# A change to a kernel

A Trainium2 kernel in Tile. Each change is traced through the code before it is run; then its result is given, and at the end why.

## The inputs

From the reference program:

~~~python
D_MODEL = 1024
BATCH = 1
SEQ = 256
DEPTH = 1
SB_WIDTH = D_MODEL // 2
SB_HEAD_DIM = 64
SB_HEADS = SB_WIDTH // SB_HEAD_DIM
SB_BLOCK = 128
HGRN_WIDTH = D_MODEL // 2
HGRN_HEAD_DIM = 128
HGRN_HEADS = HGRN_WIDTH // HGRN_HEAD_DIM
HGRN_CHUNK = 64
N_EXPERTS = 32
TOP_K = 4
D_FF = D_MODEL
SWIGLU_ALPHA = 1.702
SWIGLU_LIMIT = 7.0
EXPERT_BLOCK = 128
DEEPNORM_ALPHA = (2 * DEPTH) ** 0.25
DEEPNORM_BETA = (8 * DEPTH) ** -0.25
LN_EPS = 1e-5
RMS_EPS = 1e-6
IN_SPLITS = (SB_WIDTH, SB_WIDTH, SB_WIDTH, HGRN_WIDTH, HGRN_WIDTH, HGRN_WIDTH, HGRN_WIDTH, D_MODEL, D_MODEL)
IN_WIDTH = sum(IN_SPLITS)
GRID_W = 64
HEAD_DIM = 64
NA_HEADS = D_MODEL // 256
NA_WIDTH = NA_HEADS * HEAD_DIM
NA_KR_MAX = 8
NA_KC = 16
MLA_HEADS = D_MODEL // 128
MLA_NOPE = 64
MLA_ROPE = 32
MLA_V = 64
MLA_Q_RANK = 384
MLA_KV_RANK = 256
MLA_WIDTH = MLA_HEADS * MLA_V
ROPE_THETA = 10000.0
Q_BLOCK = 128
CONV_WIDTH = D_MODEL // 4
CONV_K = 3
D_MIX = NA_WIDTH + MLA_WIDTH + CONV_WIDTH
EPS = 1e-6
def setup_inputs(seed=0):
    out = dict(first_inputs(seed))
    for name, value in second_inputs(seed + 1).items():
        if name != "x":
            out[name + "_2"] = value
    return out
def setup_inputs(seed=0):
    import zlib
    import numpy as np
    out = dict(_drawn_inputs(seed))
    spreads = {}
    factors = {'hgrn_lb_logits': 8.0,
     'hgrn_norm_g': 6.514,
     'router_b': 6.779,
     'expert_b_up': 8.0,
     'expert_b_down': 8.0,
     'norm1_g_2': 3.602,
     'norm2_g_2': 3.8,
     'na_q_g_2': 8.0,
     'na_k_g_2': 8.0,
     'na_rpb_2': 8.0,
     'mla_q_a_g_2': 8.0,
     'mla_kv_a_g_2': 4.115,
     'mla_qn_g_2': 8.0,
     'mla_kn_g_2': 8.0,
     'mla_qr_g_2': 8.0,
     'mla_kr_g_2': 8.0,
     'conv_b_2': 64.0,
     'out_norm_g_2': 3.978}
    for name, (base, spread) in spreads.items():
        noise = np.random.default_rng([zlib.crc32(name.encode()), seed]).standard_normal(out[name].shape)
        drawn = base * np.exp(spread * noise) if base else spread * noise
        out[name] = __import__('jax').numpy.asarray(drawn.astype(out[name].dtype))
    for name, factor in factors.items():
        out[name] = (out[name] * factor).astype(out[name].dtype)
    return out
~~~

## The kernel

This version passes the check below. Parts that the changes do not touch are left out, as marked.

~~~python
import math
from contextlib import ExitStack, contextmanager
import numpy as np
import concourse.bass as bass
import concourse.tile as tile
from concourse import mybir
from concourse._compat import with_exitstack
F32 = mybir.dt.float32
F32R = mybir.dt.float32r
I32 = mybir.dt.int32
AF = mybir.ActivationFunctionType
OP = mybir.AluOpType
PSUM = bass.MemoryType.PSUM
P = 128
T = 256
D = 1024
NW = 6
NW2 = 5
ALPHA = 2.0 ** 0.25
BIG = 1.0e30
NL = 7
NE = 32
CAP = 64
def _const_blocks():
# ... lines 25 to 33 left out
        same = (s >> l) == (t >> l)
# ... lines 35 to 48 left out
    out, at, off = [], {}, 0
    for k, v in b.items():
        v = np.asarray(v, np.float32)
        out.append(v)
        at[k] = (off, v.shape[1])
        off += v.shape[1]
    return np.ascontiguousarray(np.concatenate(out, 1)), at
CONSTS, CAT = _const_blocks()
NSMALL = CAT["smask"][0]
_COLS = [("hng", 4), ("c", 8), ("n1g", 8), ("n2g", 8), ("naq", 1), ("nak", 1), ("qag", 3), ("kvag", 2), ("qcat", 1),
         ("kcat", 1), ("convw", 6), ("convb", 2), ("ong", 8), ("bada", 48), ("l1g", 8), ("l1b", 8)]
# ... lines 60 to 64 left out
def pack_cols(I):
# ... lines 66 to 71 left out
    cols = [c(I["hgrn_norm_g"]), c(I["c_2"]), c(I["norm1_g_2"]), c(I["norm2_g_2"]), rows(nq, nq), rows(nk, nk),
            c(I["mla_q_a_g_2"]), c(I["mla_kv_a_g_2"]), rows(I["mla_qn_g_2"], np.ones(32, np.float32)),
            rows(I["mla_kn_g_2"], np.ones(32, np.float32)), c(I["conv_w_2"]), c(I["conv_b_2"]), c(I["out_norm_g_2"]),
            c(I["b_ada_2"]), c(I["ln1_g"]), c(I["ln1_b"])]
# ... lines 76 to 84 left out
def rsqrt(nc, dst, ms, eps, t, scale=1.0):
    nc.vector.tensor_scalar(t, ms, scale, eps, op0=OP.mult, op1=OP.add)
    nc.scalar.activation(dst, t, AF.Ln)
    nc.scalar.activation(dst, dst, AF.Exp, scale=-0.5)
# ... lines 89 to 91 left out
def split(nc, pool, src, tag, hi_eng="act", lo_eng="dve"):
    hi = pool.tile(list(src.shape), F32R, name=tag + "h")
    lo = pool.tile(list(src.shape), F32R, name=tag + "l")
    split_into(nc, hi, lo, src, hi_eng, lo_eng)
    return hi, lo
def split_into(nc, hi, lo, src, hi_eng="act", lo_eng="dve"):
    if hi_eng == "act":
        nc.scalar.activation(hi, src, AF.Copy)
    elif hi_eng == "dve":
        nc.vector.tensor_copy(hi, src)
    else:
        nc.gpsimd.tensor_copy(hi, src)
    e = nc.vector if lo_eng == "dve" else nc.gpsimd
    e.tensor_tensor(lo, src, hi, op=OP.subtract)
# ... lines 106 to 110 left out
def after(tc, *insts):
    with ExitStack() as ctx:
        for i in insts:
            ctx.enter_context(tc.issue_after(i.ins))
        yield
def setup(ctx, tc, A):
    nc = tc.nc
    E = Env()
    E.nc, E.tc = nc, tc
    E.w2, E.turn = None, 0
    E.w = ctx.enter_context(tc.tile_pool(name="w", bufs=NW))
    E.c = ctx.enter_context(tc.tile_pool(name="c", bufs=1))
    nc.scalar.preload_act_table_set("natural_log_exp_and_others")
    E.ident = E.c.tile([P, P], F32, name="ident")
    nc.sync.dma_start(E.ident, A["consts"][:, 0:P])
    E.cols = E.c.tile([P, NCOL], F32, name="cols")
    nc.sync.dma_start(E.cols, A["cols"])
    return E
def colv(E, name, i=0, n=1, r=slice(None)):
    o = COL[name][0] + i
    return E.cols[r, o:o + n]
# ... lines 132 to 151 left out
def row_bcast(E, pool, src, n, name, **kw):
    t = pool.tile([P, n], F32, name=name, **kw)
    E.nc.sync.dma_start(t, bass.AP(tensor=src.tensor, offset=src.offset, ap=[[0, P], [1, n]]))
    return t
class LayerNorm:
    def __init__(self, E, tm):
        self.E, self.tm = E, tm
# ... lines 159 to 161 left out
            self.E.nc.vector.bn_stats(self.st[:, a, i], h[:, a, i * 256:(i + 1) * 256])
    def scales(self):
        nc, tm = self.E.nc, self.tm
        mv = tm.tile([P, 2, 2], F32, name="lnmv", bufs=1)
        rs = tm.tile([P, 2, 2], F32, name="lnrs", bufs=1)
# ... lines 167 to 177 stand in the diff
        sp2 = ctx.enter_context(tc.tile_pool(name="asp", bufs=2))
        tm = ctx.enter_context(tc.tile_pool(name="atm", bufs=2))
        pp = ctx.enter_context(tc.tile_pool(name="aps", bufs=2, space=PSUM))
        ectx = ctx.enter_context(ExitStack())
        ae = ectx.enter_context(tc.tile_pool(name="ae", bufs=1))
# ... lines 183 to 188 left out
        for c in range(0, 8, 2):
            ps = pp.tile([P, 2, T], F32, name="one")
            for j in range(2):
                for a in range(2):
                    nc.tensor.transpose(ps[:, j, a * P:(a + 1) * P], x[:, a, (c + j) * P:(c + j + 1) * P], E.ident)
            split_into(nc, xTh[:, c:c + 2], xTl[:, c:c + 2], ps)
        def proj_t(col):
            w = wsplit(win[:, col:col + 256])
            ps = pp.tile([P, 2, T], F32, name="pj")
# ... lines 198 to 201 left out
        def proj_n(col):
            w = wsplit(win[:, col:col + 256])
            ps = pp.tile([P, 2, T], F32, name="pj")
# ... lines 205 to 209 left out
        def sigm(e, ps):
            nc.scalar.activation(e, ps, AF.Exp, scale=-1.0)
            nc.vector.tensor_scalar(e, e, 2.0 ** 62, None, op0=OP.min)
            nc.scalar.activation(e, e, AF.Ln, bias=1.0)
            nc.scalar.activation(e, e, AF.Exp, scale=-1.0)
# ... lines 215 to 218 left out
        nc.sync.dma_start(lbr, bass.AP(tensor=A["hgrn_lb_logits"].tensor, offset=A["hgrn_lb_logits"].offset,
# ... lines 220 to 255 left out
        def gate_f(i, ps):
            cs = slice(i * 256, (i + 1) * 256)
            e = tm.tile([P, 2, T], F32, name="sg")
            sigm(e, ps)
            bc = lambda r: r[:, None, cs].to_broadcast([P, 2, 256])
            nc.vector.tensor_tensor(e, e, bc(oml), op=OP.mult)
            nc.vector.tensor_tensor(f[:, :, cs], e, bc(lb), op=OP.add)
            g = tm.tile([P, 2, T], F32, name="g", bufs=1)
            nc.scalar.activation(g, f[:, :, cs], AF.Ln)
            split_into(nc, gh[:, :, cs], gl[:, :, cs], g)
            nc.vector.tensor_scalar(f[:, :, cs], f[:, :, cs], -1.0, 1.0, op0=OP.mult, op1=OP.add)
        def silu_q(i, ps):
            e = tm.tile([P, 2, T], F32, name="sg")
            sigm(e, ps)
            nc.vector.tensor_tensor(qT[:, 2 * i:2 * i + 2], ps, e, op=OP.mult)
        def turn_k():
            for h in range(0, 4, 2):
                ps = pp.tile([P, 2, T], F32, name="one")
                for j in range(2):
                    for a in range(2):
                        nc.tensor.transpose(ps[:, j, a * P:(a + 1) * P], f[:, a, (h + j) * P:(h + j + 1) * P], E.ident)
                nc.scalar.activation(kT[:, h:h + 2], ps, AF.Copy)
        def copy_n(dst, i, ps):
            nc.scalar.activation(dst[:, :, i * 256:(i + 1) * 256], ps, AF.Copy)
        EX, SC, RS = {}, {}, {}
        def hg_e(h):
            hs = slice(h * P, (h + 1) * P)
            ex = ae.tile([P, 8, T], F32, name="ex", bufs=2)
            for a in range(2):
                lv = lev0 if a == 0 else lev1
                for n in range(2):
                    ps = pp.tile([P, 4, P], F32, name="one")
# ... lines 288 to 304 left out
                ps = pp.tile([P, 8, P], F32, name="big")
# ... lines 306 to 313 left out
            ps = pp.tile([P, 512], F32, name="one")
# ... lines 315 to 319 left out
            po = pp.tile([P, 512], F32, name="one")
# ... lines 321 to 326 left out
        def hg_n(h):
            pr = pp.tile([P, 512], F32, name="one")
            nc.tensor.matmul(pr[:, :T], meanm, RS[h], start=True, stop=True)
            rs = tm.tile([P, T], F32, name="rs", bufs=1)
# ... lines 331 to 334 left out
            z = pp.tile([P, 2, 512], F32, name="big")
# ... lines 336 to 350 left out
        def st_l(hp):
            z, s_ = Z[hp], S[hp]
            for hh in range(2):
                nc.tensor.matmul(z[:, hh, 0:384], K["negtri"], s_[:, hh], start=False, stop=False,
                                 skip_group_check=True)
                nc.tensor.matmul(z[:, hh, P:256], negones, s_[:, hh, 256:384], start=False, stop=True,
                                 skip_group_check=True)
            for b in (0, 256):
                nc.vector.tensor_tensor(z[:, :, b:b + P], z[:, :, b:b + P],
                                        K["cap"][:, None, :].to_broadcast([P, 2, P]), op=OP.min)
            nc.scalar.activation(s_, z[:, :, :384], AF.Exp)
        def st_v(hp):
            u = S[hp]
            po = pp.tile([P, 512], F32, name="one")
            for hh in range(2):
                h = 2 * hp + hh
                r = slice(hh * 64, hh * 64 + 64)
                nc.tensor.matmul(po[r, :T], sv[:, 0, h * 64:h * 64 + 64], u[:, hh, 0:256], start=True, stop=False)
                nc.tensor.matmul(po[r, P:T], sv[:, 1, h * 64:h * 64 + 64], u[:, hh, 256:384], start=False, stop=True)
            split_into(nc, osh[:, hp], osl[:, hp], po[:, :T])
        M = Modulation(E, A, (0,), lambda n: tm.tile([P, 512], F32, name=n, tag="sg"))
# ... lines 372 to 385 left out
        nc.scalar.activation(skT[:, 0:2], proj_t(SK), AF.Copy)
# ... lines 387 to 389 left out
        nc.scalar.activation(skT[:, 2:4], proj_t(SK + 256), AF.Copy)
# ... lines 391 to 395 left out
        nc.scalar.activation(sqT[:, 0:2], proj_t(SQ), AF.Copy, scale=0.125)
# ... lines 397 to 399 left out
        nc.scalar.activation(sqT[:, 2:4], proj_t(SQ + 256), AF.Copy, scale=0.125)
# ... lines 401 to 411 left out
        def gate_g(i, ps):
            e = tm.tile([P, 2, T], F32, name="sg")
# ... lines 414 to 416 left out
            split_into(nc, ogh[:, c], ogl[:, c], ohT[:, c])
# ... lines 418 to 429 left out
        ectx.close()
        h1 = open_h1()
        al2 = ctx.enter_context(tc.tile_pool(name="al2", bufs=1))
        def mod_step(n=1):
            for _ in range(n):
                M.step_sum(al2, pp, "one")
# ... lines 436 to 441 left out
        def branch(name, oh, ol, i):
            w = wsplit(A[name][0][:, i * 512:(i + 1) * 512])
            pss = [pp.tile([P, 2, T], F32, name="pj") for _ in range(2)]
# ... lines 445 to 449 left out
        for i in range(2):
            for jj, ps in enumerate(branch("w_branch_sb", osh, osl, i)):
# ... lines 452 to 456 left out
        for i in range(2):
            ee = []
            for jj in range(2):
                e = tm.tile([P, 2, T], F32, name="sg")
                sigm(e, proj_t(GH + (2 * i + jj) * 256))
                ee.append(e)
                mod_step()
            if i == 0:
                x = unit(E, xsrc)
                ln = LayerNorm(E, tm)
            for jj, ps in enumerate(branch("w_branch_hgrn", ogh, ogl, i)):
                c = slice(i * 4 + 2 * jj, i * 4 + 2 * jj + 2)
                nc.vector.tensor_tensor(ee[jj], ps, ee[jj], op=OP.mult)
# ... lines 470 to 480 stand in the diff
                    ts = slice(a * P, (a + 1) * P)
# ... lines 482 to 492 stand in the diff
        ps = pp.tile([P, 2, T], F32, name=tag)
        for j in range(2):
            for a in range(2):
                nc.tensor.transpose(ps[:, j, a * P:(a + 1) * P], src[:, a, (c + j) * P:(c + j + 1) * P], E.ident)
        copy(dst, c, ps)
class Experts:
    def __init__(self, E, A, pool):
        nc = E.nc
        self.E, self.A, self.wup, self.wdn = E, A, A["expert_w_up"][0], A["expert_w_down"][0]
        self.up_u, self.dn_u = {}, {}
# ... lines 503 to 508 stand in the diff
        nc.sync.dma_start(self.bdn, A["expert_b_down"][0])
        rc = pool.tile([P, 2 * P], F32, name="rc")
        o = CAT["slt"][0]
        nc.sync.dma_start(rc[:, :P], A["consts"][:, o:o + P])
        nc.gpsimd.memset(rc[:, P:], 1.0)
# ... lines 514 to 558 stand in the diff
    def bc(t):
# ... lines 560 to 576 stand in the diff
    nc.vector.tensor_tensor(eq, eq, cur, op=OP.mult)
    nc.vector.tensor_tensor(sel, gt, eq, op=OP.add)
    gates, pos = R.gates, R.pos
    ps = pp.tile([P, 3, NE], F32, name="t")
    nc.tensor.matmul(ps[:, 0], X.slt, sel[:, 0], start=True, stop=False)
    nc.tensor.matmul(ps[:, 1], X.ones, sel[:, 0], start=False, stop=False)
    nc.tensor.matmul(ps[:, 1], X.slt, sel[:, 1], start=False, stop=False)
    nc.tensor.matmul(ps[:, 2], X.ones, sel[:, 0], start=False, stop=False)
    nc.tensor.matmul(ps[:, 2], X.ones, sel[:, 1], start=False, stop=True)
    nc.vector.tensor_tensor(gates, lg, bc(m8[:, :, 0:1]), op=OP.subtract)
# ... lines 587 to 590 left out
    nc.vector.tensor_reduce(cnt, gates, op=OP.add, axis=mybir.AxisListType.X)
    nc.vector.reciprocal(cnt, cnt)
    nc.vector.tensor_tensor(gates, gates, bc(cnt), op=OP.mult)
    over = rp.tile([P, 2, NE], F32, name="over")
    mc = rp.tile([P, 1], F32, name="mc")
    flag = rp.tile([P, 1], I32, name="flag")
    nc.vector.scalar_tensor_tensor(pos, ps[:, 0:2], 1.0, sel, op0=OP.add, op1=OP.mult)
    nc.vector.tensor_scalar(pos, pos, -1.0, None, op0=OP.add)
    nc.vector.tensor_reduce(mc, ps[:, 2], op=OP.max, axis=mybir.AxisListType.X)
# ... lines 600 to 610 stand in the diff
    with ExitStack() as ctx:
        b1 = ctx.enter_context(tc.tile_pool(name="b1", bufs=1))
        pp = ctx.enter_context(tc.tile_pool(name="bps", bufs=1, space=PSUM))
        R = Env()
        R.hh = hh = b1.tile([P, 2, D], F32R, name="hh")
        R.hl = hl = b1.tile([P, 2, D], F32R, name="hl")
# ... lines 617 to 625 stand in the diff
                prep_sin(E)
                prep_bias(E, loaded)
        def b_down():
            gT = b1.tile([NE, T], F32, name="gT")
            ps = pp.tile([P, 2, P], F32, name="t")
            for a in range(2):
                nc.tensor.transpose(ps[:NE, a], gates[:, a], E.ident)
            nc.scalar.activation(gT, ps[:NE], AF.Copy)
            for a in range(2):
                for i in range(2):
                    ps = pp.tile([P, 512], F32, name="c")
                    nc.tensor.matmul(ps, gT[:, a * P:(a + 1) * P], X.bdn[:, i * 512:(i + 1) * 512], start=True,
                                     stop=True)
                    c = slice(i * 512, (i + 1) * 512)
# ... lines 640 to 656 stand in the diff
                for j in range(2):
                    cs_ = slice((c + j) * P, (c + j + 1) * P)
                    for a in range(2):
                        for part in (hh, hl):
                            nc.tensor.matmul(ps[:, j], part[:, a, cs_], dm[:, a].rearrange("p e s -> p (e s)"),
                                             start=(n == 0), stop=(n == 7))
                            n += 1
                for j in range(2):
                    g_, b_ = colv(E, "l1g", c + j), colv(E, "l1b", c + j)
                    if j == 0:
                        nc.scalar.activation(xg[:, c + j], ps[:, j], AF.Identity, bias=b_, scale=g_)
                    else:
                        nc.vector.tensor_scalar(xg[:, c + j], ps[:, j], g_, b_, op0=OP.mult, op1=OP.add)
            xgs[g] = xg
            Dm[g] = dg
        def prep_g(g):
            dg = Dm[g]
            for e in range(2):
                ps = pp.tile([P, 2, T], F32, name="t")
                for ee in range(2):
                    for a in range(2):
                        nc.tensor.transpose(ps[:, ee, a * P:(a + 1) * P],
                                            dg[:, a, 2 * e + ee].rearrange("p i s -> p (i s)"), E.ident)
                G = tm.tile([P, 2, T], F32, name="G", bufs=4)
                nc.scalar.activation(G, ps, AF.Copy)
                Gs[4 * g + 2 * e], Gs[4 * g + 2 * e + 1] = G[:, 0], G[:, 1]
        acts = {}
        def up(e):
            xg = xgs[e // 4]
            sl = slice((e % 4) * CAP, (e % 4 + 1) * CAP)
            ps = pp.tile([P, 2, 512], F32, name="up", bufs=2)
            sel_e = E.ident[0:NE, e:e + 1].to_broadcast([NE, CAP])
            for b in range(2):
                for i in range(2):
                    c = slice(b * 1024 + i * 512, b * 1024 + (i + 1) * 512)
                    nc.tensor.matmul(ps[i * 64:(i + 1) * 64, b], sel_e, bup[:, c], start=True, stop=False)
            for k in range(8):
                for b in range(2):
                    for i in range(2):
# ... lines 696 to 702 stand in the diff
            for b in range(2):
                for j in range(2):
                    nc.tensor.transpose(ps[:, 2 * b + j], act[:, b, j * P:(j + 1) * P], E.ident)
            aT = tm.tile([P, 4, P], F32, name="aT")
            nc.scalar.activation(aT, ps, AF.Copy)
            y = pp.tile([P, 512], F32, name="y")
            for c in range(8):
                b, i, j = c // 4, (c // 2) % 2, c % 2
                for oh in range(2):
                    nc.tensor.matmul(y[oh * 64:(oh + 1) * 64], aT[:, 2 * b + j, i * 64:(i + 1) * 64],
                                     dn_u[e][c // 2][:, c % 2, oh * 512:(oh + 1) * 512], start=(c == 0), stop=(c == 7))
            ys = tm.tile([P, 512], F32, name="ys")
            nc.scalar.activation(ys, y, AF.Copy)
            for a in range(2):
                for oh in range(2):
                    r = slice(oh * 64, (oh + 1) * 64)
                    pc = pp.tile([P, 512], F32, name="c", bufs=1)
                    nc.tensor.matmul(pc, Gs[e][r, a * P:(a + 1) * P], ys[r], start=True, stop=True)
# ... lines 721 to 742 stand in the diff
    s = tm.tile(shape, F32, name="sws" + n, bufs=1)
    l = tm.tile(shape, F32, name="swl" + n, bufs=1)
    act = tm.tile(shape, F32, name="act" + n)
    sl = (slice(None),) * (len(shape) - 1)
    nc.vector.tensor_scalar(g, ps[sl + (slice(0, None, 2),)], 7.0, None, op0=OP.min)
    sg = nc.scalar.activation(s, g, AF.Sigmoid, scale=1.702)
    nc.vector.tensor_scalar(l, ps[sl + (slice(1, None, 2),)], 7.0, -7.0, op0=OP.min, op1=OP.max)
# ... lines 750 to 765 stand in the diff
                    w8 = tm.tile([P, NE], F32, name="w8")
                    nc.vector.tensor_scalar(w8, it, at, None, op0=OP.is_equal)
# ... lines 768 to 789 stand in the diff
                        nc.scalar.activation(aT[:, 4 * b:4 * b + 4], ps, AF.Copy)
                    ys = [pp.tile([P, 512], F32, name=n) for n in ("y", "c")]
                    for c in range(8):
                        u = tm.tile([P, D], F32, name="ou")
                        nc.sync.dma_start(u, wdn[bass.ds(e, 1), c * P:(c + 1) * P, :].rearrange("o p c -> (o p) c"))
                        for j in range(2):
                            nc.tensor.matmul(ys[j], aT[:, c], u[:, j * 512:(j + 1) * 512], start=(c == 0), stop=(c == 7))
                    for j in range(2):
                        d = acc[:, a, j * 512:(j + 1) * 512]
                        nc.vector.scalar_tensor_tensor(d, ys[j], wt, d, op0=OP.mult, op1=OP.add)
def load_late(E, A, tmp):
    nc = E.nc
    o, w = CAT["grp"]
    E.grp = E.late.tile([P, w], F32, name="kgrp")
# ... lines 804 to 808 left out
    nc.sync.dma_start(gr, bass.AP(tensor=A["ropeg"].tensor, offset=A["ropeg"].offset, ap=[[0, P], [32, 2], [1, 32]]))
# ... lines 810 to 814 left out
    E.bias = E.late.tile([P, 2, 4, T], F32, name="nabias")
    z = A["rpbx"]
    for r in range(4):
        src = bass.AP(tensor=z.tensor, offset=z.offset + (3 - r) * 64, ap=[[28 * 64, 64], [7 * 64, 4], [1, T]])
        h = (r % 2) * 64
        nc.sync.dma_start(E.bias[h:h + 64, r // 2], src)
    return inv, gr, pos, ok
def prep_c(E, tmp, loaded):
# ... lines 823 to 830 left out
    E.cs = E.late.tile([P, 2, 2, 16], F32, name="cossin")
# ... lines 832 to 836 left out
    for i, quarter in ((0, 0.25), (1, 0.0)):
        d = E.cs[:, i]
# ... lines 839 to 847 left out
    E.ropeC = E.late.tile([P, 2, 2, 32], F32, name="ropeC")
    E.ropeS = E.late.tile([P, 2, 2, 32], F32, name="ropeS")
# ... lines 850 to 855 left out
def prep_sin(E):
    nc = E.nc
    last = nc.scalar.activation(E.cs, E.cs, AF.Sin)
    for i in range(2):
        for h in range(2):
            hs = slice(16 * h, 16 * h + 16)
            for t, k in ((E.ropeC, 0), (E.ropeS, 1)):
                nc.gpsimd.tensor_tensor(t[:, i, :, hs], t[:, i, :, hs], E.cs[:, k], op=OP.mult)
    return last
def prep_mod(E, A):
    nc = E.nc
    E.mod = E.c.tile([P, 48], F32, name="mod")
    E.cact = E.c.tile([P, 8], F32, name="cact")
    e = E.c.tile([P, 8], F32, name="cacte")
    cv = colv(E, "c", 0, 8)
    nc.scalar.activation(e, cv, AF.Exp, scale=-1.0)
    nc.vector.tensor_scalar(e, e, 2.0 ** 62, None, op0=OP.min)
    nc.scalar.activation(e, e, AF.Ln, bias=1.0)
    nc.scalar.activation(e, e, AF.Exp, scale=-1.0)
    nc.vector.tensor_mul(E.cact, cv, e)
    E.one = E.c.tile([P, 1], F32, name="one1")
    nc.vector.memset(E.one, 1.0)
def prep_bias(E, loaded):
    ok = loaded[3]
    for a in range(2):
        b = E.bias[:, a].rearrange("p h (j w) -> p (h j) w", j=4)
        for i, op in ((0, OP.mult), (1, OP.add)):
            E.nc.gpsimd.tensor_tensor(b, b, ok[:, None, i * 64:(i + 1) * 64].to_broadcast([P, 16, 64]), op=op)
class Modulation:
    def __init__(self, E, A, thirds, rows):
        self.E, self.w, self.rows = E, A["w_ada_2"][0], rows
# ... lines 887 to 892 left out
    def step_sum(self, pool, pp, tag):
        nc, E = self.E.nc, self.E
# ... lines 895 to 898 left out
        if k == 0:
            self.acc = pool.tile([P, 2048], F32, name="moda")
            nc.scalar.activation(self.acc, u, AF.Copy, scale=E.cact[:, 0:1])
        else:
            nc.scalar.activation(u, u, AF.Copy, scale=E.cact[:, k:k + 1])
            nc.gpsimd.tensor_tensor(self.acc, self.acc, u, op=OP.add)
# ... lines 905 to 911 left out
        nc, E = self.E.nc, self.E
# ... lines 913 to 924 left out
        nc, E, j = self.E.nc, self.E, self.j
# ... lines 926 to 929 left out
        ps = pp.tile([P, 4, P], F32, name=tag)
# ... lines 931 to 935 left out
def phase_c(E, A, x1, out, tap):
    nc, tc = E.nc, E.tc
    with ExitStack() as ctx:
# ... lines 939 to 950 left out
        with ExitStack() as ctx2:
            c2 = ctx2.enter_context(tc.tile_pool(name="c2", bufs=1))
            tm = ctx2.enter_context(tc.tile_pool(name="ctm", bufs=2))
            pp = ctx2.enter_context(tc.tile_pool(name="cps", bufs=1, space=PSUM))
            pj_ctx = ctx2.enter_context(ExitStack())
            pj = pj_ctx.enter_context(tc.tile_pool(name="cpj", bufs=3, space=PSUM))
# ... lines 957 to 961 left out
            lng = row_bcast(E, c2, A["ln2_g"], D, "lng")
            lnb = row_bcast(E, c2, A["ln2_b"], D, "lnb")
            ln = LayerNorm(E, tm)
# ... lines 965 to 993 left out
                ps = pj.tile([P, 2, T], F32, name="pj")
# ... lines 995 to 1001 left out
                ps = pj.tile([P, 2, T], F32, name="pj")
# ... lines 1003 to 1009 left out
                    ps = pj.tile([P, 2, T], F32, name="pj")
# ... lines 1011 to 1015 left out
            def bc(r, n):
# ... lines 1017 to 1030 left out
            X = mybir.AxisListType.X
# ... lines 1032 to 1051 left out
            def c_norm():
                ss = tm.tile([P, 3, 2, 3], F32, name="css", bufs=1)
                parts = ((0, 384), (384, 640), (640, 672))
                for i, (c0, c1_) in enumerate(parts):
                    for a in range(2):
                        sq = tm.tile([P, 2, T], F32, name="gsq", bufs=3)
                        n = c1_ - c0
                        nc.scalar.activation(sq.rearrange("p a b -> p (a b)")[:, :n], raw[:, a, c0:c1_], AF.Square,
                                             scale=n ** -0.5, accum_out=ss[:, 0, a, i:i + 1])
# ... lines 1061 to 1070 left out
                    ps = pj.tile([P, 2, T], F32, name="pj")
# ... lines 1072 to 1079 left out
                    ps = pj.tile([P, 4, P], F32, name="pj")
# ... lines 1081 to 1098 left out
                    pq = pj.tile([P, 512], F32, name="pj")
# ... lines 1100 to 1116 left out
            def mix_norm(c, src):
# ... lines 1118 to 1120 left out
                def rest():
                    pm = pp.tile([P, 512], F32, name="t")
                    nc.tensor.matmul(pm[:, :T], E.grp, sq, start=True, stop=True)
                    rs = tm.tile([P, T], F32, name="mrs", bufs=1)
# ... lines 1125 to 1173 left out
            def score(i):
                ps = pp.tile([P, 2, T], F32, name="s", bufs=2)
                if i < 4:
# ... lines 1177 to 1181 left out
                    scale = 1.0
                else:
# ... lines 1184 to 1186 left out
                    s, scale = ps, 96.0 ** -0.5
# ... lines 1188 to 1226 left out
            def open_wacc():
                pj_ctx.close()
                wo = ctx2.enter_context(tc.tile_pool(name="cwo", bufs=1, space=PSUM))
                wacc.extend(wo.tile([P, 2, T], F32, name=f"wo{i}") for i in range(4))
            later = []
            fill = {
                0: conv_a, 1: conv_b,
                2: lambda: head_t(qc.rearrange("p a h d -> p a (h d)"), q3, 96, 8, colv(E, "qcat", r=slice(0, 96)), 96),
                3: lambda: later.extend(conv_c()),
                4: lambda: transpose_rows(E, pj, x1, x1T, "pj", lambda d, c, ps: nc.scalar.activation(d[:, c:c + 2], ps, AF.Copy)),
# ... lines 1237 to 1259 left out
            nc.vector.memset(m1024, 1.0 / D)
# ... lines 1261 to 1276 left out
            for c in range(8):
# ... lines 1278 to 1280 left out
                split_into(nc, hTh[:, c], hTl[:, c], h)
            if tap:
                tap("x2T", x1T)
        with ExitStack() as ctx2:
            c3 = ctx2.enter_context(tc.tile_pool(name="c3", bufs=1))
            tm = ctx2.enter_context(tc.tile_pool(name="dtm", bufs=2))
# ... lines 1287 to 1290 left out
            with tc.tile_pool(name="dps", bufs=2, space=PSUM) as pp:
                for i in range(11):
                    pss = []
                    for base in (0, FF):
# ... lines 1295 to 1300 left out
                        pss.append(ps)
                    s = tm.tile([P, 2, T], F32, name="sg")
                    nc.scalar.activation(s, pss[0], AF.Silu)
                    nc.vector.tensor_tensor(s, s, pss[1], op=OP.mult)
                    split_into(nc, ah[:, 2 * i:2 * i + 2], al[:, 2 * i:2 * i + 2], s)
            with tc.tile_pool(name="eps", bufs=1, space=PSUM) as pp:
# ... lines 1307 to 1315 left out
                o = c3.tile([P, 2, D], F32, name="o")
# ... lines 1317 to 1319 left out
                for a in range(2):
                    for c in range(0, 8, 4):
                        ps = pp.tile([P, 4, P], F32, name="t", bufs=2)
                        for j in range(4):
                            nc.tensor.transpose(ps[:, j], x1T[:, c + j, a * P:(a + 1) * P], E.ident)
                        nc.scalar.activation(o[:, a, c * P:(c + 4) * P], ps.rearrange("p a b -> p (a b)"), AF.Copy)
                    nc.sync.dma_start(out[0, a * P:(a + 1) * P, :], o[:, a])
_SMALL = ("hgrn_norm_g", "c_2", "norm1_g_2", "norm2_g_2", "na_q_g_2", "na_k_g_2", "mla_q_a_g_2", "mla_kv_a_g_2",
          "mla_qn_g_2", "mla_qr_g_2", "mla_kn_g_2", "mla_kr_g_2", "conv_w_2", "conv_b_2", "out_norm_g_2", "b_ada_2",
          "na_rpb_2", "ln1_g", "ln1_b")
_INS = ["x", "w_in", "hgrn_lb_logits", "w_branch_sb", "w_branch_hgrn", "w_out", "ln1_g", "ln1_b", "router_w",
# ... lines 1331 to 1333 left out
def kernel_body(ctx, tc, A, out):
    nc = tc.nc
    E = setup(ctx, tc, A)
    prep_mod(E, A)
    wctx = ExitStack()
# ... lines 1339 to 1350 stand in the diff
        nc.scalar.preload_act_table_set("natural_log_exp_and_others")
    phase_c(E, A, acc, out, None)
def kernel(**inputs):
    import concourse.bacc as bacc
    from concourse.bass_utils import run_bass_kernel_spmd
# ... lines 1356 to 1361 left out
    arrays, A = {}, {}
    for name, a in given.items():
        arrays[f"in_{name}_dram"] = a
        A[name] = nc.dram_tensor(f"in_{name}_dram", a.shape, mybir.dt.from_np(a.dtype), kind="ExternalInput").ap()
    out = nc.dram_tensor("out_0_dram", (1, T, D), F32, kind="ExternalOutput").ap()
# ... lines 1367 to 1370 left out
~~~

## The check

Each version is built for the chip and then run in the instruction-level simulator with its race detector on. The run must end, and the outputs must be finite and agree with the reference within bounds. A version can fail by a data race, a semaphore race, a deadlock, NaN or inf, wrong values, a read of memory that it has not written, or a refusal by the build. The simulator fills memory that was never written with NaN and refuses most reads of bytes that still belong to an earlier tile. Tile gives a tile its slot at its first write; tiles of one tag take their slots in the order in which the code first writes them, while other ready work may be reordered; a deadlock over slots is found when the kernel is built. The race detector takes semaphore waits and drains, with what follows from them, as order. Queue order serves between TensorE's matmuls and transposes, except in the row-tile case below; on another engine it does not order a compute instruction's write after an earlier compute instruction's read, whatever the distance. It also counts as data races, when nothing orders them, two engines on one PSUM bank and 32-partition quadrant, reads included; two matmuls from different row tiles of one tiling mode into one bank and quadrant; and two Pool instructions in which different Q7 cores both read or both write the same 16 partitions, the cores being counted from each operand's start partition. A wait on an engine's compute instruction covers its earlier compute instructions. Most reads of SBUF or PSUM bytes last written under another tensor's name are refused, padding included.

## Change 1, to the kernel above

~~~diff
--- before.py
+++ after.py
@@ -167,11 +167,12 @@
         for a in range(2):
             nc.vector.bn_aggr(mv[:, a], self.st[:, a].rearrange("p a b -> p (a b)"))
         rsqrt(nc, rs[:, 0], mv[:, :, 1], 1e-5, rs[:, 1])
-        self.mu, self.rs = mv[:, :, 0], rs[:, 0]
+        self.mu, self.rs, self.nrs = mv[:, :, 0], rs[:, 0], rs[:, 1]
+        nc.vector.tensor_scalar(self.nrs, self.rs, -1.0, None, op0=OP.mult)
     def normal(self, h, a, c):
         self.E.nc.vector.tensor_scalar(h[:, a, c], h[:, a, c], self.mu[:, a:a + 1], self.rs[:, a:a + 1],
                                        op0=OP.subtract, op1=OP.mult)
-def phase_a(E, A, open_h1, ahead):
+def phase_a(E, A, open_h1, experts):
     nc, tc = E.nc, E.tc
     with ExitStack() as ctx:
         al = ctx.enter_context(tc.tile_pool(name="al", bufs=1))
@@ -470,11 +471,28 @@
                 nc.vector.tensor_add(gs[:, c], gs[:, c], ee[jj])
                 split_into(nc, meh[:, c], mel[:, c], gs[:, c])
         mod_step(8)
+        X = experts()
+        pl = pp.tile([P, T], F32, name="big")
+        X.fold_ln(pp, "one")
+        hTs = {}
+        def h_turn(i):
+            ps = pp.tile([P, 2, T], F32, name="one")
+            for j in range(2):
+                for a in range(2):
+                    nc.tensor.transpose(ps[:, j, a * P:(a + 1) * P], h1[:, a, (2 * i + j) * P:(2 * i + j + 1) * P],
+                                        E.ident)
+            hTs[i] = tm.tile([P, 2, T], F32, name="hTr", tag="sg")
+            nc.scalar.activation(hTs[i], ps, AF.Copy)
+        def h_logit(i):
+            for k in (2 * i, 2 * i + 1):
+                r = slice(32 * (k % 4), 32 * (k % 4) + 32)
+                nc.tensor.matmul(pl[r], X.grw[:, k], hTs[i][:, k % 2], start=(k < 4), stop=(k >= 4),
+                                 tile_position=(0, r.start))
         for i in range(4):
             cs = slice(i * 256, (i + 1) * 256)
             w = wsplit(A["w_out"][0][:, cs])
             if i == 3:
-                ahead()
+                X.load_up(0)
             ps = pp.tile([P, 2, T], F32, name="pj")
             for k in range(8):
                 for a in range(2):
@@ -482,11 +500,23 @@
                     mm3(nc, ps[:, a], (meh[:, k, ts], mel[:, k, ts]), w(k, slice(0, 256)), k + a == 0, k + a == 8)
             nc.vector.scalar_tensor_tensor(h1[:, :, cs], x[:, :, cs], ALPHA, ps, op0=OP.mult, op1=OP.add)
             ln.chunk(h1, i)
+            if i > 1:
+                h_logit(i - 2)
+            if i > 0:
+                h_turn(i - 1)
+        h_logit(2)
+        h_turn(3)
+        h_logit(3)
+        lt = tm.tile([P, T], F32, name="lt", tag="sg")
+        nc.scalar.activation(lt, pl, AF.Copy)
+        ps = pp.tile([P, 2, NE], F32, name="pj")
+        for a in range(2):
+            nc.tensor.matmul(ps[:, a], lt[:, a * P:(a + 1) * P], X.fold, start=(a == 0), stop=(a == 1))
         ln.scales()
-        for i in range(4):
-            for a in range(2):
-                ln.normal(h1, a, slice(i * 256, (i + 1) * 256))
-        return h1
+        X.logits(ps, ln)
+        for a in range(2):
+            ln.normal(h1, a, slice(0, D))
+        return h1, X
 def transpose_rows(E, pp, src, dst, tag, copy):
     nc = E.nc
     for c in range(0, 8, 2):
@@ -503,6 +533,9 @@
         self.rw = pool.tile([P, 8, NE], F32, name="rw")
         nc.sync.dma_start(self.rw, A["router_w"][0].rearrange("(k p) e -> p k e", p=P))
         self.rb = row_bcast(E, pool, A["router_b"], NE, "rb")
+        self.lg = pool.tile([P, 2, NE], F32, name="lg")
+        self.cr = pool.tile([P, 2, NE], F32, name="cr")
+        self.grw = pool.tile([P, 8, NE], F32, name="grw")
         self.bup = pool.tile([NE, 2048], F32, name="bup")
         nc.sync.dma_start(self.bup, A["expert_b_up"][0])
         self.bdn = pool.tile([NE, D], F32, name="bdn")
@@ -514,45 +547,38 @@
         self.slt, self.ones = rc[:, :P], rc[:, P:]
         self.it = pool.tile([P, CAP], F32, name="it")
         nc.gpsimd.iota(self.it, pattern=[[1, CAP]], base=0, channel_multiplier=0, allow_small_or_imprecise_dtypes=True)
+        self.scan = pool.tile([P, 2, NE], F32, name="scan")
+        nc.gpsimd.memset(self.scan, 1.0)
+        nc.gpsimd.memset(self.scan[:, :, 0:1], 0.0)
         self.fold = pool.tile([P, NE], F32, name="fold")
         nc.vector.tensor_reduce(self.fold, E.ident.rearrange("p (g e) -> p e g", g=4), op=OP.add,
                                 axis=mybir.AxisListType.X)
+    def fold_ln(self, pp, tag):
+        nc, E = self.E.nc, self.E
+        nc.vector.tensor_tensor(self.grw, self.rw, colv(E, "l1g", 0, 8)[:, :, None].to_broadcast([P, 8, NE]),
+                                op=OP.mult)
+        ps = pp.tile([P, 2, NE], F32, name=tag)
+        for k in range(8):
+            nc.tensor.matmul(ps[:, 0], self.ones, self.grw[:, k], start=(k == 0), stop=False)
+        for k in range(8):
+            nc.tensor.matmul(ps[:, 1], colv(E, "l1b", k).to_broadcast([P, P]), self.rw[:, k], start=False,
+                             stop=(k == 7))
+        nc.vector.tensor_copy(self.cr[:, 0], ps[:, 0])
+        nc.vector.tensor_add(self.cr[:, 1], ps[:, 1], self.rb)
+    def logits(self, z, ln):
+        nc = self.E.nc
+        for a in range(2):
+            d = self.lg[:, a]
+            nc.vector.scalar_tensor_tensor(d, self.cr[:, 0], ln.mu[:, a:a + 1], z[:, a], op0=OP.mult, op1=OP.subtract)
+            nc.vector.scalar_tensor_tensor(d, d, ln.nrs[:, a:a + 1], self.cr[:, 1], op0=OP.mult, op1=OP.add)
     def load_up(self, e):
         self.up_u[e] = [unit(self.E, self.wup[e, k * P:(k + 1) * P, :]) for k in range(8)]
     def load_dn(self, e):
         self.dn_u[e] = [unit(self.E, self.wdn[e, c * 2 * P:(c + 1) * 2 * P, :].rearrange("(c p) d -> p c d", p=P))
                         for c in range(4)]
-def route(E, A, X, rp, pp, R, h):
+def route(E, X, rp, pp, R):
     nc, tc = E.nc, E.tc
-    lng = row_bcast(E, rp, A["ln1_g"], D, "lng")
-    lnb = row_bcast(E, rp, A["ln1_b"], D, "lnb")
-    for t in (lng, lnb):
-        nc.scalar.activation(t, t, AF.Copy, scale=ALPHA)
-    hT = rp.tile([P, 8, T], F32, name="hT")
-    for c in range(0, 8, 2):
-        ps = pp.tile([P, 2, T], F32, name="gtcy"[c // 2])
-        for j in range(2):
-            for a in range(2):
-                nc.tensor.transpose(ps[:, j, a * P:(a + 1) * P], h[:, a, (c + j) * P:(c + j + 1) * P], E.ident)
-        for j in range(2):
-            g, b = colv(E, "l1g", c + j), colv(E, "l1b", c + j)
-            if j == 0:
-                nc.scalar.activation(hT[:, c + j], ps[:, j], AF.Identity, bias=b, scale=g)
-            else:
-                nc.vector.tensor_scalar(hT[:, c + j], ps[:, j], g, b, op0=OP.mult, op1=OP.add)
-    pl = pp.tile([P, T], F32, name="t")
-    for k in range(8):
-        r = slice(32 * (k % 4), 32 * (k % 4) + 32)
-        nc.tensor.matmul(pl[r], X.rw[:, k], hT[:, k], start=(k < 4), stop=(k >= 4), tile_position=(0, r.start))
-    lt = rp.tile([P, T], F32, name="lt")
-    nc.scalar.activation(lt, pl, AF.Copy)
-    ps = pp.tile([P, 2, NE], F32, name="c")
-    for a in range(2):
-        nc.tensor.matmul(ps[:, a], lt[:, a * P:(a + 1) * P], X.fold, start=(a == 0), stop=(a == 1))
-    lg = rp.tile([P, 2, NE], F32, name="lg")
-    nc.vector.tensor_tensor(lg, ps, X.rb[:, None, :].to_broadcast([P, 2, NE]), op=OP.add)
-    for a in range(2):
-        split_into(nc, R.hh[:, a], R.hl[:, a], h[:, a], lo_eng=("dve", "pool")[a])
+    lg = X.lg
     m8 = rp.tile([P, 2, 8], F32, name="m8")
     for a in range(2):
         nc.vector.max(m8[:, a], lg[:, a])
@@ -560,17 +586,13 @@
         return t.to_broadcast([P, 2, NE])
     gt = rp.tile([P, 2, NE], F32, name="gt")
     eq = rp.tile([P, 2, NE], F32, name="eq")
-    cs = [rp.tile([P, 2, NE], F32, name=f"cs{i}") for i in range(2)]
+    cur = rp.tile([P, 2, NE], F32, name="cur")
     cnt = rp.tile([P, 2, 1], F32, name="cnt")
     nc.vector.tensor_tensor(gt, lg, bc(m8[:, :, 3:4]), op=OP.is_gt)
     nc.vector.tensor_tensor(eq, lg, bc(m8[:, :, 3:4]), op=OP.is_equal)
     nc.vector.tensor_reduce(cnt, gt, op=OP.add, axis=mybir.AxisListType.X)
-    cur, i = eq, 0
-    for sh in (1, 2, 4, 8, 16):
-        n = cs[i]
-        nc.vector.tensor_copy(n[:, :, :sh], cur[:, :, :sh])
-        nc.vector.tensor_tensor(n[:, :, sh:], cur[:, :, sh:], cur[:, :, :NE - sh], op=OP.add)
-        cur, i = n, 1 - i
+    flat = lambda t: t.rearrange("p a e -> p (a e)")
+    nc.vector.tensor_tensor_scan(flat(cur), flat(X.scan), flat(eq), 0.0, op0=OP.mult, op1=OP.add)
     sel = rp.tile([P, 2, NE], F32, name="sel")
     nc.vector.tensor_tensor(cur, cur, bc(cnt), op=OP.add)
     nc.vector.tensor_scalar(cur, cur, 4.0, None, op0=OP.is_le)
@@ -600,11 +622,7 @@
     nc.vector.tensor_scalar(mc, mc, float(CAP), None, op0=OP.is_gt)
     nc.vector.tensor_copy(flag, mc)
     nc.vector.scalar_tensor_tensor(over, pos, float(CAP), gates, op0=OP.is_ge, op1=OP.mult)
-    for a in range(2):
-        e = nc.vector if a == 0 else nc.gpsimd
-        e.tensor_tensor(h[:, a], h[:, a], lng, op=OP.mult)
-        e.tensor_tensor(h[:, a], h[:, a], lnb, op=OP.add)
-    overflow(E, A, rp, pp, hT, over, X.ones, h, flag)
+    R.over, R.flag = over, flag
 def phase_b(E, A, X, acc):
     nc, tc = E.nc, E.tc
     up_u, dn_u, bup, it = X.up_u, X.dn_u, X.bup, X.it
@@ -617,9 +635,23 @@
         R.gates = gates = b1.tile([P, 2, NE], F32, name="gates")
         R.pos = pos = b1.tile([P, 2, NE], F32, name="pos")
         loaded = load_late(E, A, b1)
-        with tc.tile_pool(name="brt", bufs=1) as rp:
-            route(E, A, X, rp, pp, R, acc)
-        tm = ctx.enter_context(tc.tile_pool(name="btm", bufs=2))
+        tx = ctx.enter_context(tc.tile_pool(name="btx", bufs=2))
+        octx = ExitStack()
+        rp = octx.enter_context(tc.tile_pool(name="brt", bufs=1))
+        route(E, X, rp, pp, R)
+        for a in range(2):
+            for i in range(2):
+                c = slice(i * 512, (i + 1) * 512)
+                split_into(nc, hh[:, a, c], hl[:, a, c], acc[:, a, c], lo_eng=("dve", "pool")[i])
+        def scale_acc():
+            lng = row_bcast(E, rp, A["ln1_g"], D, "lng")
+            lnb = row_bcast(E, rp, A["ln1_b"], D, "lnb")
+            for t in (lng, lnb):
+                nc.scalar.activation(t, t, AF.Copy, scale=ALPHA)
+            for a in range(2):
+                e = nc.vector if a == 0 else nc.gpsimd
+                e.tensor_tensor(acc[:, a], acc[:, a], lng, op=OP.mult)
+                e.tensor_tensor(acc[:, a], acc[:, a], lnb, op=OP.add)
         def late():
             with after(tc, *sw_last, last_dg[0]):
                 prep_c(E, b1, loaded)
@@ -640,17 +672,17 @@
                     nc.vector.tensor_tensor(acc[:, a, c], acc[:, a, c], ps, op=OP.add)
         Dm, xgs, Gs, last_dg = {}, {}, {}, []
         def prep_x(g):
-            dm = tm.tile([P, 2, 4, CAP], F32R, name="dm")
+            dm = tx.tile([P, 2, 4, CAP], F32R, name="dm")
             es = slice(4 * g, 4 * g + 4)
             for a in range(2):
                 nc.vector.tensor_tensor(dm[:, a], it[:, None, :].to_broadcast([P, 4, CAP]),
                                         pos[:, a, es, None].to_broadcast([P, 4, CAP]), op=OP.is_equal)
-            dg = tm.tile([P, 2, 4, 2, CAP], F32, name="dg", bufs=1)
+            dg = tx.tile([P, 2, 4, 2, CAP], F32, name="dg", bufs=1)
             for a in range(2):
                 for i in range(2):
                     last_dg[:] = [nc.gpsimd.tensor_tensor(dg[:, a, :, i], dm[:, a].bitcast(F32),
                                             gates[:, a, es, None].to_broadcast([P, 4, CAP]), op=OP.mult)]
-            xg = tm.tile([P, 8, T], F32, name="xg")
+            xg = tx.tile([P, 8, T], F32, name="xg")
             for c in range(0, 8, 2):
                 ps = pp.tile([P, 2, T], F32, name="g" if g else "gtcy"[c // 2])
                 n = 0
@@ -696,7 +728,7 @@
                         c = slice(b * 1024 + i * 512, b * 1024 + (i + 1) * 512)
                         nc.tensor.matmul(ps[i * 64:(i + 1) * 64, b], xg[:, k, sl], up_u[e][k][:, c],
                                          start=False, stop=(k == 7))
-            acts[e] = swiglu(nc, tm, ps, [P, 2, 256])
+            return ps
         def dn(e):
             act = acts.pop(e)
             ps = pp.tile([P, 4, P], F32, name="t")
@@ -721,22 +753,25 @@
                     c = slice(oh * 512, (oh + 1) * 512)
                     nc.vector.tensor_tensor(acc[:, a, c], acc[:, a, c], pc, op=OP.add)
         prep_x(0)
-        for e in range(NE + 1):
+        ps = up(0)
+        scale_acc()
+        overflow(E, A, X, rp, pp, R, acc)
+        octx.close()
+        tm = ctx.enter_context(tc.tile_pool(name="btm", bufs=2))
+        acts[0] = swiglu(nc, tm, ps, [P, 2, 256])
+        prep_g(0)
+        b_down()
+        for e in range(1, NE + 1):
             if e == 2:
                 late()
             if e < NE:
-                if e:
-                    X.load_up(e)
-                up(e)
-                if e == 0:
-                    prep_g(0)
-                    b_down()
+                X.load_up(e)
+                acts[e] = swiglu(nc, tm, up(e), [P, 2, 256])
                 if e % 4 == 1 and e // 4 + 1 < 8:
                     prep_x(e // 4 + 1)
                     prep_g(e // 4 + 1)
-            if e:
-                X.load_dn(e - 1)
-                dn(e - 1)
+            X.load_dn(e - 1)
+            dn(e - 1)
 sw_last = []
 def swiglu(nc, tm, ps, shape, n=""):
     g = tm.tile(shape, F32, name="swg" + n, bufs=1)
@@ -750,16 +785,28 @@
     nc.vector.scalar_tensor_tensor(l, l, 1.0, g, op0=OP.add, op1=OP.mult)
     sw_last[:] = [sg, nc.vector.tensor_mul(act, l, s)]
     return act
-def overflow(E, A, b1, pp, hT, over, ones, acc, flag):
+def overflow(E, A, X, b1, pp, R, acc):
     nc, tc = E.nc, E.tc
     wup, wdn, bup = A["expert_w_up"][0], A["expert_w_down"][0], A["expert_b_up"][0]
     it = b1.tile([P, NE], F32, name="ite")
     nc.gpsimd.iota(it, pattern=[[1, NE]], base=0, channel_multiplier=0, allow_small_or_imprecise_dtypes=True)
     at = b1.tile([P, 1], F32, name="at")
-    nc.vector.memset(at, -1.0)
+    nc.gpsimd.memset(at, -1.0)
+    over, ones = R.over, X.ones
+    ups = pp.tile([P, 2, 512], F32, name="up", bufs=2)
     with ExitStack() as ctx:
         tm = ctx.enter_context(tc.tile_pool(name="otm", bufs=1))
-        with tc.If(nc.values_load(flag[0:1, 0:1], min_val=0, max_val=1) > 0):
+        with tc.If(nc.values_load(R.flag[0:1, 0:1], min_val=0, max_val=1) > 0):
+            idr = tm.tile([P, P], F32R, name="idr")
+            nc.scalar.activation(idr, E.ident, AF.Copy)
+            hT = tm.tile([P, 8, T], F32, name="hT")
+            for k in range(8):
+                ps = pp.tile([P, 2, T], F32, name="g")
+                for a in range(2):
+                    for n, part in enumerate((R.hh, R.hl)):
+                        nc.tensor.matmul(ps[:, 0, a * P:(a + 1) * P], part[:, a, k * P:(k + 1) * P], idr,
+                                         start=(a + n == 0), stop=(a + n == 2))
+                nc.scalar.activation(hT[:, k], ps[:, 0], AF.Identity, bias=colv(E, "l1b", k), scale=colv(E, "l1g", k))
             with tc.For_i(0, NE, 1) as e:
                 nc.vector.tensor_scalar(at, at, 1.0, None, op0=OP.add)
                 for a in range(2):
@@ -768,22 +815,20 @@
                     nc.vector.tensor_mul(w8, w8, over[:, a])
                     wt = tm.tile([P, 1], F32, name="wt")
                     nc.vector.tensor_reduce(wt, w8, op=OP.add, axis=mybir.AxisListType.X)
-                    ups = [pp.tile([P, 2, 512], F32, name="up", bufs=2) for _ in range(2)]
-                    for j in range(4):
-                        br = tm.tile([1, 512], F32, name="br")
-                        nc.sync.dma_start(br, bup[bass.ds(e, 1), j * 512:(j + 1) * 512])
-                        nc.tensor.matmul(ups[j // 2][:, j % 2], ones[0:1], br, start=True, stop=False)
-                    for k in range(8):
-                        for b in range(2):
+                    aT = tm.tile([P, 8, P], F32, name="oaT")
+                    for b in range(2):
+                        for j in range(2):
+                            br = tm.tile([1, 512], F32, name="br")
+                            nc.sync.dma_start(br, bup[bass.ds(e, 1), (2 * b + j) * 512:(2 * b + j + 1) * 512])
+                            nc.tensor.matmul(ups[:, j], ones[0:1], br, start=True, stop=False)
+                        for k in range(8):
                             u = tm.tile([P, D], F32, name="ou")
                             nc.sync.dma_start(u, wup[bass.ds(e, 1), k * P:(k + 1) * P, b * D:(b + 1) * D]
                                               .rearrange("o p c -> (o p) c"))
                             for j in range(2):
-                                nc.tensor.matmul(ups[b][:, j], hT[:, k, a * P:(a + 1) * P],
-                                                 u[:, j * 512:(j + 1) * 512], start=False, stop=(k == 7))
-                    aT = tm.tile([P, 8, P], F32, name="oaT")
-                    for b in range(2):
-                        act = swiglu(nc, tm, ups[b], [P, 2, 256], "o")
+                                nc.tensor.matmul(ups[:, j], hT[:, k, a * P:(a + 1) * P], u[:, j * 512:(j + 1) * 512],
+                                                 start=False, stop=(k == 7))
+                        act = swiglu(nc, tm, ups, [P, 2, 256], "o")
                         ps = pp.tile([P, 4, P], F32, name="t")
                         for j in range(4):
                             nc.tensor.transpose(ps[:, j], act[:, j // 2, (j % 2) * P:(j % 2 + 1) * P], E.ident)
@@ -1339,12 +1384,12 @@
     X = []
     def open_h1():
         acc = ctx.enter_context(tc.tile_pool(name="h1p", bufs=1, side="right")).tile([P, 2, D], F32, name="acc")
-        X.append(Experts(E, A, wctx.enter_context(tc.tile_pool(name="bc", bufs=1, side="right"))))
+        X.append(wctx.enter_context(tc.tile_pool(name="bc", bufs=1, side="right")))
         E.w2 = wctx.enter_context(tc.tile_pool(name="w2", bufs=NW2, side="right"))
         return acc
-    acc = phase_a(E, A, open_h1, lambda: X[0].load_up(0))
+    acc, X = phase_a(E, A, open_h1, lambda: Experts(E, A, X[0]))
     E.late = ctx.enter_context(tc.tile_pool(name="late", bufs=1))
-    phase_b(E, A, X[0], acc)
+    phase_b(E, A, X, acc)
     wctx.close()
     E.w2 = None
     with tc.issue_after(sw_last[0].ins):
~~~

### Trace

1. The diff in order:
- `LayerNorm.scales`: keeps `rs[:, 1]` as `nrs`, one Vector write.
- `phase_a`, middle: builds `X` there. `pl` is on tag "big", `fold_ln` on "one", `h_turn` on "one" and "sg", `h_logit` into `pl`.
- `phase_a`, tail: `lt` on "sg", logits on "pj", `X.logits`, wider `normal`, returns `h1, X`.
- `Experts`: new `lg`, `cr`, `grw`, `scan`; new `fold_ln` and `logits`.
- `route`: transposes, router matmuls, splits and acc scaling go; a scan replaces five shift-add steps; `over` and `flag` pass through `R`.
- `phase_b`: pools `btx`, `brt`, `btm`; splits by halves; `scale_acc`; `up(0)` ahead of `overflow`; the loop starts at 1.
- `overflow`: one `ups` made outside the If; `idr` and `hT` rebuilt inside it.
- `tile_two_blocks_kernel`: only the pool goes into the list; the lambda makes `Experts`.

2. `nrs`. `rsqrt(nc, rs[:, 0], mv[:, :, 1], 1e-5, rs[:, 1])` writes `rs[:, 1]` as scratch on Vector, and Ln on ScalarE reads it. The new write takes `self.rs`, which comes from the output of the later Exp, so it depends on that Exp, which follows the Ln. No reader of the scratch remains. Closed.

3. Python names. Does the lambda see the list? `acc, X = phase_a(...)` rebinds `X` only after the return, and the lambda runs inside, after `open_h1` appended. `X[0]` is the "bc" pool. Its tiles are made after "w2" was opened; `atm` and `al` likewise gain tiles after later pools open. In `phase_b` the closures `prep_g` and `dn` use `tm`, bound before `prep_g(0)`; `up` and `prep_x(0)`, which run earlier, no longer use it.

4. PSUM of `phase_a`, bufs=2: "one" 2 KiB x 2, "pj" 2 KiB x 2, "big" 4 KiB x 2, in all 2 + 2 + 4 = 8 banks. `pl` is smaller than a "big" slot, so the total stays 8. The printed "big" users belong to the attention part, which ended at `ectx.close()`.

5. `fold_ln`. k=0 on `ps[:, 0]` has start=True and clears the bank's bits. The first write of `ps[:, 1]` has start=False; its bits are clear, so it overwrites, and k=1..7 add. The Trainium skill's PSUM page gives this as a working idiom for groups on disjoint columns. `ones.T @ grw` is the sum over channels of w*g in every row. `colv(E, "l1b", k).to_broadcast([P, P])` has step 0 in the free dimension and gives the sum of b*w. `rw` is laid out `(k p)`. Vector reads one PSUM operand each time. `ones`, `rw` and `rb` are written in the constructor.

6. The trips of the `w_out` loop.
- i=0: h1 chunk 0 only.
- i=1: `h_turn(0)` reads columns 0..255, complete.
- i=2: `h_logit(0)`, k=0,1 with start on quadrants 0,1; `h_turn(1)`.
- i=3: `h_logit(1)`, k=2,3 with start on quadrants 2,3; `h_turn(2)`.
- After: `h_logit(2)`, k=4,5 add on quadrants 0,1; `h_turn(3)`; `h_logit(3)`, k=6,7 on 2,3.

Does a start clear another quadrant's partial sum? The zero region is bank x written quadrants, and M is 32, so each start clears its own. All sit at row 0 with K=128, so no two row tiles meet in the bank. For "sg" (2 slots), each turn's tile is last read by its logit before the second next turn writes: `hTs[2]` waits on `h_logit(0)`, issued earlier. No cycle.

7. Algebra. z = sum h*g*w. `logits` gives (G*mu - z) * (-rs) + B = rs*(z - mu*G) + B, and B includes `rb`. That is the former logit with different rounding. `ln.mu` and `ln.nrs` are set in `ln.scales()` before `X.logits`. The first op has `cr[:, 0]` in SBUF and `z` in PSUM; the second has both in SBUF at partition 0. `normal` on h1 comes after the transposes that read the raw values, a dependence on tracked tiles. Could rounding swap a top-4 choice? The difference is at fp32 level, so this is small but not provable from the code.

8. The scan. `flat(X.scan)` is 0 at expert 0 of each a and 1 elsewhere. With op0 mult, op1 add: cur[0] = 0*0.0 + eq[0]; cur[31] = the sum of 32; cur[32] = 0*cur[31] + eq[32], restarted; cur[63] = the second half's sum. This is the inclusive prefix sum of the old five steps. Operands are F32 in SBUF from partition 0. The two Pool memsets of `scan` overlap, and Tile orders them as writes to one tracked tile; both start at partition 0, so each Q7 core overwrites its own partitions.

9. Splits and scaling. Who needs the unscaled value? `hh` and `hl` read `acc` right after `route`; `scale_acc` writes `acc` later in program order, so those are tracked write-after-read pairs. `prep_x(0)` reads only `hh`, `hl` and `pos`. `overflow` adds to `acc` after the scaling, as `b_down` and `dn` do.

10. PSUM of `phase_b`: g, t, c, y one bank each, "up" 2 x 2 banks, total 8. `up(0)` holds slot one of "up" until `swiglu` after the If. `ups` takes slot two, and the If needs only that one; the old pair would have needed both. Does `up(1)` wait for ever? Its slot frees after `swiglu` of 0 or after the If, neither depending on `up(1)`. Tags "g", "t", "c", "y" inside the If follow `prep_x(0)`, whose readers are ScalarE and Vector instructions ahead of the If.

11. `ups` across loop trips. For b=0, matmuls then `swiglu` read; for b=1, start=True on each of its two banks. The next trip is behind the loop's back-edge barrier. Bias row (2b+j)*512 equals the former j*512 for j = 0..3. `ups` is first written inside the loop though made outside; no instruction outside reads it, so a branch not taken leaves no unwritten read. `at` is now a Pool memset, ordered by Tile before Vector's increment.

12. The rebuilt `hT`. a=0,n=0 starts the bank and columns 0..127; a=0,n=1 adds; a=1,n=0 finds clear bits in 128..255 and overwrites; n=1 adds and stops. Output is channel by token. Both operands are F32R. Identity with g and b restores the old unscaled `hT`.

13. SBUF at the deepest point of `phase_b`, in bytes:
- c 1280, acc 8192, bc 16640, w and w2 11 x 8192 = 90112: 116224.
- late about 9984 with a 128-column `grp`: 126208.
- b1 about 19300 (`hh`, `hl` 16384, gates and pos 512, `gT` 1024, small temporaries partly unseen): 145500.
- btx 4096 + 4096 + 16384 = 24576: about 170100.
- brt, with `lng` and `lnb` 8192, about 9800: 179900.
- otm 512 + 8192 + 160 + 2048 + 4096 + 4096 + 8192 = 27296: about 207200.

The limit is 224 - 16 = about 208 KiB, leaving roughly 5.6 KB; unseen lines would have to add that much. After `octx.close()`, btm needs 26624, about 196700 in all. `phase_a` grows by 1792; its full sum cannot be formed from the printed lines.

14. Pool order: otm closes before brt, brt before btm opens, btx stays below. That is LIFO. The weight queue is unchanged: load_up(0), load_up(1), load_dn(0). `late()` at e=2 finds `sw_last` from expert 1 and `last_dg` from `prep_x(1)`, both outside the If.

15. Weighing. No certain fault was found. What remains are space margins (step 13), a close router tie (step 7) and the builder's handling of a tile first written in the loop (step 11). The riskiest new access is the live `up(0)` bank pair across the If; `ups = pp.tile([P, 2, 512], F32, name="up", bufs=2)`, a single tile in the other slot, closes it. The forecast is a pass.

Verdict before the run: it passes the check (chance of passing: 82 in 100).

### Result

The version passed the check.

## Why change 1 passed

A near version deadlocked:

~~~text
DeadlockException: Deadlock detected!
Tile dg_3380 (needed by I-3381, InstTensorTensor from kernel.py::683) is waiting for a slot of tag 'dg' (without tag= or offset=, a tile's tag is its name) of pool 'btx' (bufs=1); all of that tag's slots are held by dg_2787.
Tile up_2975 (needed by I-2905, BassTileConditionalBlock from kernel.py::798) is waiting for a slot of tag 'up' (without tag= or offset=, a tile's tag is its name) of pool 'bps' (bufs=2); only 1 of that tag's slots is held (by up_2837), but this control-flow block can't start until as many are free as its body uses.
[cut]
~~~

From that version to this one:

~~~diff
--- before.py
+++ after.py
@@ -794,4 +794,5 @@
     nc.gpsimd.memset(at, -1.0)
     over, ones = R.over, X.ones
+    ups = pp.tile([P, 2, 512], F32, name="up", bufs=2)
     with ExitStack() as ctx:
         tm = ctx.enter_context(tc.tile_pool(name="otm", bufs=1))
@@ -815,20 +816,18 @@
                     wt = tm.tile([P, 1], F32, name="wt")
                     nc.vector.tensor_reduce(wt, w8, op=OP.add, axis=mybir.AxisListType.X)
-                    ups = [pp.tile([P, 2, 512], F32, name="up", bufs=2) for _ in range(2)]
-                    for j in range(4):
-                        br = tm.tile([1, 512], F32, name="br")
-                        nc.sync.dma_start(br, bup[bass.ds(e, 1), j * 512:(j + 1) * 512])
-                        nc.tensor.matmul(ups[j // 2][:, j % 2], ones[0:1], br, start=True, stop=False)
-                    for k in range(8):
-                        for b in range(2):
+                    aT = tm.tile([P, 8, P], F32, name="oaT")
+                    for b in range(2):
+                        for j in range(2):
+                            br = tm.tile([1, 512], F32, name="br")
+                            nc.sync.dma_start(br, bup[bass.ds(e, 1), (2 * b + j) * 512:(2 * b + j + 1) * 512])
+                            nc.tensor.matmul(ups[:, j], ones[0:1], br, start=True, stop=False)
+                        for k in range(8):
                             u = tm.tile([P, D], F32, name="ou")
                             nc.sync.dma_start(u, wup[bass.ds(e, 1), k * P:(k + 1) * P, b * D:(b + 1) * D]
                                               .rearrange("o p c -> (o p) c"))
                             for j in range(2):
-                                nc.tensor.matmul(ups[b][:, j], hT[:, k, a * P:(a + 1) * P],
-                                                 u[:, j * 512:(j + 1) * 512], start=False, stop=(k == 7))
-                    aT = tm.tile([P, 8, P], F32, name="oaT")
-                    for b in range(2):
-                        act = swiglu(nc, tm, ups[b], [P, 2, 256], "o")
+                                nc.tensor.matmul(ups[:, j], hT[:, k, a * P:(a + 1) * P], u[:, j * 512:(j + 1) * 512],
+                                                 start=False, stop=(k == 7))
+                        act = swiglu(nc, tm, ups, [P, 2, 256], "o")
                         ps = pp.tile([P, 4, P], F32, name="t")
                         for j in range(4):
~~~

The delicate place is tag "up" of pool `bps`, with `bufs=2`. `ps = up(0)` now runs before `overflow`. Its reader, `acts[0] = swiglu(nc, tm, ps, [P, 2, 256])`, comes after `octx.close()`, in a `btm` pool opened afterwards. One slot is therefore held across the If.

The message states the deciding rule: a control-flow block "can't start until as many are free as its body uses". The near version built two tiles for each `a` in the body, `ups = [pp.tile(...) for _ in range(2)]`. With one slot held by up_2837, only one was free, so up_2975 and its block could not start. The swiglu that would release up_2837 likely waited in turn for that block, since `btm` opens once `brt` is closed. The wait of dg_3380 on dg_2787 likely follows from this, as `prep_g(0)` comes after the If.

Here a single `ups = pp.tile([P, 2, 512], F32, name="up", bufs=2)` takes the remaining slot, and both halves b=0 and b=1 reuse it. Each half restarts both banks with `start=True`, and `swiglu` reads b=0 before b=1 overwrites it. In the kernel before the change, `up(0)` ran after `route` had finished `overflow`, so no "up" slot was held and the pair fitted.

On a chip. No chip run of this version is shown, and a pass in the simulator leaves that open.

The trace in hindsight. The forecast was right. Step 10 decided it: "the old pair would have needed both" is what the near version's message shows.

Step 9 is false in "`prep_x(0)` reads only `hh`, `hl` and `pos`". It also reads `it`, `gates` and the `l1g` and `l1b` columns. None of these is `acc`, so its conclusion stands.

Recounted and confirmed: 16640 for bc, 27296 for otm, 26624 for btm, 1792 of growth, 8 banks in each phase.

The pass settles the doubts on SBUF space (step 13), a router tie on the tested inputs (step 7) and a tile first written inside the loop (step 11). Steps 4 and 13 leaned partly on left-out lines.

To carry over. When work that holds a PSUM slot is moved ahead of a Tile If, and its reader comes after the If, count the slots of that tag that the If's body uses against those still free. Where the body is the first to write its tiles of that tag, as here, the block starts only when all of them are free.
